# A change to a kernel

A Trainium2 kernel in raw Bass. Each change is traced through the code before it is run; then its result is given, and at the end why.

## The inputs

From the reference program:

~~~python
D_MODEL = 2048
BATCH = 1
SEQ = 256
DEPTH = 1
HEAD_DIM = 128
N_HEADS_A = 8
N_HEADS_B = 8
D_A = N_HEADS_A * HEAD_DIM
D_B = N_HEADS_B * HEAD_DIM
D_MIX = D_A + D_B
IDX_HEADS = 16
IDX_DIM = 64
DSA_TOPK_MAX = 256
MOBA_BLOCK = 256
MOBA_TOPK_MAX = 3
DSA_Q_CHUNK = 64
MOBA_Q_CHUNK = 16
RMS_EPS = 1e-6
NEG_INF = -1e30
COL_WIDTHS = [D_A, D_A, D_A, D_A,
              IDX_HEADS * IDX_DIM, IDX_DIM, IDX_HEADS,
              D_B, D_B, D_B, D_B]
D_IN = sum(COL_WIDTHS)
COL_SPLITS = [int(s) for s in np.cumsum(COL_WIDTHS)[:-1]]
D_MIX_2 = D_MODEL
RWKV_HEAD = 64
RWKV_WIDTH = D_MIX_2 // 2
RWKV_HEADS = RWKV_WIDTH // RWKV_HEAD
DECAY_LORA = 64
AAA_LORA = 64
GATE_LORA = 160
GN_EPS = 64e-5
QK_NOPE = 128
QK_ROPE = 64
V_HEAD = 128
MLA_WIDTH = D_MIX_2 - RWKV_WIDTH
MLA_HEADS = MLA_WIDTH // V_HEAD
Q_LORA = 512
KV_LORA = 512
ROPE_THETA = 10000.0
Q_BLOCK = 128
D_FF = 5632
CONV_W = 3
NORM_EPS = 1e-6
NEG_INF_2 = -1e30
D_IN_2 = sum(IN_SPLITS)
def setup_inputs(seed=0):
    out = dict(first_inputs(seed))
    for name, value in second_inputs(seed + 1).items():
        if name != "x":
            out[name + "_2"] = value
    return out
def setup_inputs(seed=0):
    import zlib
    import numpy as np
    out = dict(_drawn_inputs(seed))
    spreads = {}
    factors = {'b_ada': 5.589,
     'g_norm': 4.218,
     'q_norm_a': 8.0,
     'k_norm_a': 8.0,
     'k_norm_idx': 5.782,
     'q_norm_b': 8.0,
     'k_norm_b': 8.0,
     'rwkv_w2_2': 64.0,
     'rwkv_k_k_2': 27.481,
     'rwkv_gn_w_2': 16.184,
     'rwkv_gn_b_2': 45.61,
     'mla_q_norm_g_2': 8.0,
     'mla_kv_norm_g_2': 5.574,
     'ffn_conv_b_2': 27.61,
     'rwkv_k_a_2': 5.085,
     'rwkv_r_k_2': 3.729,
     'ffn_norm_g_2': 7.636}
    for name, (base, spread) in spreads.items():
        noise = np.random.default_rng([zlib.crc32(name.encode()), seed]).standard_normal(out[name].shape)
        drawn = base * np.exp(spread * noise) if base else spread * noise
        out[name] = jnp.asarray(drawn.astype(out[name].dtype))
    for name, factor in factors.items():
        out[name] = (out[name] * factor).astype(out[name].dtype)
    return out
~~~

## The kernel

This version passes the check below. Parts that the changes do not touch are left out, as marked.

~~~python
from contextlib import ExitStack
import numpy as np
import concourse.bass as bass
from concourse import mybir
F32 = mybir.dt.float32
F32R = mybir.dt.float32r
I32 = mybir.dt.int32
ALU = mybir.AluOpType
ACT = mybir.ActivationFunctionType
AX_X = mybir.AxisListType.X
ds = bass.ds
P = 128
L = 256
TT = L // P
D = 2048
KT = D // P
DH = 128
HEADS = 8
D_A = HEADS * DH
IDX_HEADS, IDX_DIM, TOPK = 16, 64, 64
IDX_COL = 4 * D_A
KW_COL = IDX_COL + IDX_HEADS * IDX_DIM
KW = IDX_DIM + IDX_HEADS
B_COL = KW_COL + KW
EPS = 1e-6
NEG = -1e30
SPAN = P + L
NSLOT = 4
PK = 4
PIECES = KT // PK
CH = 512
# ... lines 32 to 64 left out
class Chain:
    def __init__(self, eng, sem):
        self.eng, self.sem, self.n, self.i, self.per = eng, sem, 0, None, 0
    def value(self):
        return self.n if self.i is None else self.i * self.per + self.n
    def mark(self, ins):
        ins.then_inc(self.sem, 1)
# ... lines 72 to 78 left out
    def enter(self, i, per):
        self.i, self.per, self.start = i, per, self.n
    def leave(self, times):
        assert self.n - self.start == self.per, (self.n - self.start, self.per)
        self.n, self.i = self.start + self.per * times, None
class Steps:
    def __init__(self, sem, names):
        self.sem, self.names, self.at = sem, names, 0
    def mark(self, ins, name):
        assert self.names[self.at % len(self.names)] == name, (self.names[self.at % len(self.names)], name)
        self.at += 1
        ins.then_inc(self.sem, 1)
    def wait(self, eng, name, step):
        eng.wait_ge(self.sem, step * len(self.names) + (self.names.index(name) + 1))
def build(nc, a, out):
    ctx = ExitStack()
    with ctx:
        def sb(name, *shape, dt=F32):
            return ctx.enter_context(nc.sbuf_tensor(name, [P, *shape], dt))
        def sem(name):
            return ctx.enter_context(nc.semaphore(name))
        BANK = [ctx.enter_context(nc.psum_tensor(f"bank{i}", [P, 512], F32)) for i in range(8)]
# ... lines 101 to 105 left out
        WR = sb("WR", 4096, NSLOT, PK * CH)
        WL = sb("WL", 4096, NSLOT, PK * CH, dt=F32R)
        WH = sb("WH", 12288, 2, PK * CH, dt=F32R)
        HX = sb("HX", 16384, 2, KT, L, dt=F32R)
        HH, HL = HX[:, 0], HX[:, 1]
        CW = sb("CW", 16384, KT, 32)
# ... lines 112 to 120 left out
        slope = sb("slope", 27072, 2 * HEADS)
# ... lines 122 to 125 left out
        def at(off, *shape):
            n = int(np.prod(shape))
            assert off + n <= ARENA, (off, n)
            v = arena[:, off:off + n]
            used[0] = off + n
            if len(shape) == 1:
                return v
            names = "abcd"[:len(shape)]
            return v.rearrange(f"p ({' '.join(names)}) -> p {' '.join(names)}",
                               **{m: s for m, s in zip(names[1:], shape[1:])})
# ... lines 136 to 139 left out
        cs = small[:, 48:64]
# ... lines 141 to 155 left out
        V1 = at(0, 2, TT, D_A)
        Z1 = at(4096, 2, TT, D_A)
        QT = at(8192, 2, HEADS, L)
        KTT = at(12288, 2, HEADS, L)
        XN = at(8192, TT, D)
# ... lines 161 to 165 left out
        Pr = at(17664, 2, SPAN)
        PTs = at(18432, 2, SPAN)
# ... lines 168 to 170 left out
        KB = at(22688, 2, L)
        relu = at(23200, 2, CH)
        score = at(24224, SPAN)
# ... lines 174 to 180 stand in the diff
        group_col = ident[:].rearrange("p (g m) -> p g m", m=32)[:, :, 0]
        ones = level0T
        wo_tmp = at(10752, 2, CH)
# ... lines 184 to 193 left out
        QN = at(13696, HEADS, L)
        KN = at(15744, HEADS, L)
# ... lines 196 to 207 left out
        XN2 = at(13696, TT, D)
# ... lines 209 to 232 left out
        RK = WR[:, 2, :].rearrange("p (f n) -> p f n", f=8)
# ... lines 234 to 255 left out
        XN3 = at(16384, TT, D)
        fg_row = at(20480, D)
        hf4 = at(0, 2, 2, L)
        AH = sb("AH", 27088 + 22576, 2, PK, L, dt=F32R)
        AL = sb("AL", 27088 + 13872, 2, PK, L, dt=F32R)
        piece_in = [sem(f"piece_in{s}") for s in range(NSLOT)]
        piece_done = sem("piece_done")
# ... lines 263 to 266 left out
        rows_clear, consts_set = sem("rows_clear"), sem("consts_set")
        pool_chain, dve_chain_s, act_chain_s = sem("pool_chain"), sem("dve_chain"), sem("act_chain")
        colsT_ready, cols_ready = sem("colsT_ready"), sem("cols_ready")
# ... lines 270 to 275 stand in the diff
        ki_var, ki_rstd, kix_ready, kixT_ready, kb_ready = map(sem, ["ki_var", "ki_rstd", "kix_ready", "kixT_ready", "kb_ready"])
        idx_ready, relu_ready, relu_used = sem("idx_ready"), sem("relu_ready"), sem("relu_used")
        chunk_out, head_var, head_rstd, head_normed, headT_ready, headT_taken = map(
            sem, ["chunk_out", "head_var", "head_rstd", "head_normed", "headT_ready", "headT_taken"])
# ... lines 280 to 283 left out
        row_took, bgate_in, c_in, cT_ready, x_scaled = map(sem, ["row_took", "bgate_in", "c_in", "cT_ready", "x_scaled"])
        x_updated = sem("x_updated")
        stored = sem("stored")
        hi_ready, lo_ready, ht_ready, a_ready, c_wide = map(
            sem, ["hi_ready", "lo_ready", "ht_ready", "a_ready", "c_wide"])
# ... lines 289 to 312 left out
        def attention_pe(pe, heads, base, qk, v, Pr, PTs, beside=lambda h: None):
# ... lines 314 to 324 left out
            for h in range(heads):
# ... lines 326 to 328 left out
                for n, c0 in enumerate((0, P, 2 * P)):
                    last = pe.transpose(BANK[2 + h % 2][:, n * P:(n + 1) * P], Pr[:, h % 2, c0:c0 + P], ident[:])
# ... lines 331 to 338 left out
                pt = PTs[:, h % 2]
                pe.matmul(o[:, 0:DH], pt[:, 0:P], v(h, 0), start=True, stop=True)
                pe.matmul(o[:, DH:2 * DH], pt[:, P:2 * P], v(h, 0), start=True, stop=False)
                pe.matmul(o[:, DH:2 * DH], pt[:, 2 * P:3 * P], v(h, 1), start=False, stop=True) \
                    .then_inc(out_ready, 1)
        def attention_act(act, heads, base, S_sb, Pr, PTs, beside=lambda h: None):
            def exps(h):
# ... lines 346 to 348 left out
                for t, (c0, w) in enumerate(((0, P), (P, L))):
                    act.activation(Pr[:, h % 2, c0:c0 + w], S_sb[:, h % 2, c0:c0 + w], ACT.Exp,
                                   bias=nmax[:, 2 * h + t:2 * h + t + 1],
                                   accum_out=rowsum[:, 2 * h + t:2 * h + t + 1]).then_inc(probs_ready, 1)
            def turn(h):
# ... lines 354 to 356 left out
                act.activation(PTs[:, h % 2, :], BANK[2 + h % 2][:, 0:SPAN], ACT.Copy).then_inc(probsT_taken, 1)
# ... lines 358 to 364 left out
        def attention_dve(dve, own, heads, base, bias, coef, emit, S_sb, beside=lambda h: None):
# ... lines 366 to 376 left out
            def finish(h):
# ... lines 378 to 380 left out
                for t in range(TT):
                    emit(h, t, BANK[6 + h % 2][:, t * DH:(t + 1) * DH],
# ... lines 383 to 394 left out
        ACT_RKV = 38
        n_ada = 0
# ... lines 397 to 404 stand in the diff
        n_low = n_c + 3 * PIECES
        n_uq = n_low + 2
        n_ukv = n_uq + 4
        n_g2 = n_ukv + 4
        n_wo2 = n_g2 + 2
# ... lines 410 to 416 stand in the diff
                   [((0, 256), 1, (256, 512)), ((256, 320), 2, (0, 64))]]
        def width_of(n):
            if n == n_kw:
                return P
            if n_c <= n < n_low:
                return C_WIDTH[(n - n_c) // PIECES]
            if n_wag <= n < n_wag + PIECES:
                return 3 * P
            return CH
        def tiles_of(n):
            return KT if n == n_kw else PK
        def nth(n):
            return n - sum(whole(m) for m in range(n))
        n_end = n_dn + 4 * (FT // PK)
# ... lines 431 to 461 left out
        def view(tensor, at_slot, width, k=PK):
# ... lines 463 to 466 left out
        def _(sp):
            def load(n, src, width, k=PK, shift=0):
                if n >= NSLOT or not isinstance(shift, int):
                    sp.wait_ge(piece_done, shift + (n - NSLOT + 1))
                sp.dma_start(view(WR, n % NSLOT, width, k), src).then_inc(piece_in[n % NSLOT], 16)
            def chunk(n, w, c0, width, shift=0):
                for q in range(PIECES):
                    src = w[q * PK * P:(q + 1) * PK * P, ds(c0, width)]
                    load(n + q, src.rearrange("(k p) n -> p k n", p=P), width, shift=shift)
            w_ada, w_in, w_out = a["w_ada"][0], a["w_in"][0], a["w_out"][0]
            def ada_row(n, k, c0):
                if n >= NSLOT:
                    sp.wait_ge(piece_done, n - NSLOT + 1)
                sp.dma_start(WR[:, n % NSLOT, :], w_ada[k * P:(k + 1) * P, c0:c0 + D]).then_inc(piece_in[n % NSLOT], 16)
            for k in range(NSLOT):
                ada_row(n_ada + k, k, D)
            sp.wait_ge(rows_clear, 1)
            for name, _ in PARAMS:
# ... lines 485 to 489 left out
                if name == "rwkv_mu_2":
                    for r0, rn, c0, w in ((0, 26, 0, P), (26, 1, 26 * P, 32)):
                        sp.dma_start(rows[row + r0:row + r0 + rn, g, 0:w],
                                      v[c0:c0 + rn * w].rearrange("(a n) -> a n", a=rn)).then_inc(params_in, 16)
                else:
                    sp.dma_start(rows[row:row + r, g, :], v.rearrange("(a n) -> a n", n=P)).then_inc(params_in, 16)
            for tap in range(3):
                g, row, r = VEC[f"conv{tap}"]
                sp.dma_start(rows[row:row + r, g, :],
                              a["ffn_conv_w_2"][0, tap, :].rearrange("(a n) -> a n", n=P)).then_inc(params_in, 16)
            sp.dma_start(kin_g, a["k_norm_idx"][0:1, :].to_broadcast([P, IDX_DIM])).then_inc(params_in, 16)
            for k in range(NSLOT, KT):
                ada_row(n_ada + k, k, D)
            for k in range(KT):
                ada_row(n_ada + KT + k, k, 0)
# ... lines 505 to 514 stand in the diff
            with sp.Fori(0, 6) as i:
                chunk(n_rkv, w_in2, i * CH, CH, shift=i * PIECES)
            chunk(n_wag, w_in2, WAG_COL, 3 * P)
            for j in range(3):
                chunk(n_c + PIECES * j, w_in2, CQ_COL + sum(C_WIDTH[:j]), C_WIDTH[j])
            def low_rank(n, name, p0, r0, r):
                sp.wait_ge(piece_done, n - NSLOT + 1)
                sp.dma_start(WR[p0:p0 + r, n % NSLOT, 0:RW], a[name][0, r0:r0 + r, :]).then_inc(piece_in[n % NSLOT], 16)
            low_rank(n_low, "rwkv_w2_2", 0, 0, 64)
            low_rank(n_low + 1, "rwkv_a2_2", 64, 0, 64)
            for n, w, width in ((n_uq, w_uq, 2 * (DH + ROPE)), (n_ukv, w_ukv, 4 * DH)):
                for j in range(4):
                    load(n + j, w[:, j * width:(j + 1) * width].rearrange("(k p) n -> p k n", p=P), width)
            low_rank(n_g2, "rwkv_g2_2", 0, 0, P)
            low_rank(n_g2 + 1, "rwkv_g2_2", 0, P, 32)
            for m, (c, q) in enumerate(WO2_ORDER):
                if m == 1:
                    sp.wait_ge(bonus_ready, 4)
                elif m == 2:
                    sp.wait_ge(y_sum, 1)
                src = a["w_out_2"][0][q * PK * P:(q + 1) * PK * P, c * CH:(c + 1) * CH]
                load(n_wo2 + m, src.rearrange("(k p) n -> p k n", p=P), CH)
            with sp.Fori(0, FF // CH) as i:
                for j, w in enumerate(("ffn_w_gate_2", "ffn_w_up_2")):
                    chunk(n_gu + PIECES * j, a[w][0], i * CH, CH, shift=i * (2 * PIECES))
            wd = a["ffn_w_down_2"][0]
            with sp.Fori(0, FT // PK) as i:
                for c in range(4):
                    src = wd[ds(i * (PK * P), PK * P), c * CH:(c + 1) * CH]
                    load(n_dn + c, src.rearrange("(k p) n -> p k n", p=P), CH, shift=i * PIECES)
            for s in range(2):
                for t in range(TT):
                    sp.wait_ge(fin_ready, TT * s + t + 1)
                    o = slice(s * D // 2, (s + 1) * D // 2)
                    sp.dma_start(out[0, t * P:(t + 1) * P, o], XN3[:, t, o]).then_inc(stored, 16)
            sp.wait_ge(stored, 16 * 2 * TT)
        @block.gpsimd
        def _(pool):
            own = Chain(pool, pool_chain)
            pool.memset(rows[:, :, :], 0.0).then_inc(rows_clear, 1)
            own.link(pool.memset(ones, 1.0))
# ... lines 556 to 567 left out
            for h in range(2 * HEADS):
                pool.memset(slope[:, h:h + 1], float(np.float32(2.0 ** (-8.0 * (h % HEADS + 1) / HEADS)))) \
# ... lines 570 to 573 left out
                    low_part(pool, n, s, more, lo_ready)
            def lows(first, end):
                with pool.Fori(0, (end - first) // PIECES) as i:
# ... lines 577 to 584 stand in the diff
            own.link(pool.memset(head_ones, 0.0))
            own.link(pool.affine_select(out=I2, in_=I2, compare_op=ALU.not_equal, fill=1.0, base=0,
                                        pattern=[[-1, N]], channel_multiplier=1))
# ... lines 588 to 593 left out
            R_, K_, V_ = RKV[:, 0:8], RKV[:, 8:16], RKV[:, 16:24]
            pool.wait_ge(rw_small_took, 16)
            pool.wait_ge(piece_done, n_low)
# ... lines 597 to 606 left out
            pool.wait_ge(piece_done, n_g2)
# ... lines 608 to 610 left out
            for f in range(8):
                ins = pool.tensor_scalar(RK[:, f, :], RK[:, f, :], col("rwkv_r_k_2", f), None, ALU.mult)
            ins.then_inc(rk_ready, 1)
            pool.wait_ge(rk_ready, 1)
            pool.wait_ge(piece_done, n_g2)
            pool.wait_ge(kk_ready, 1)
            def fold(dst, src):
                own.link(pool.tensor_tensor(dst, src[:, 0:N], src[:, N:2 * N], ALU.add))
# ... lines 619 to 640 left out
            def below_level(m, s, c):
                if c >= 1:
                    P_.wait(pool, f"T{m}_{s}", c - 1)
                L_.mark(pool.tensor_tensor(LM[s][m - 1], LBr[c % 2][s][:, :, 1, :],
                                           level[m].unsqueeze(1).to_broadcast([P, 4, N]), ALU.mult), f"M{m}_{s}")
# ... lines 646 to 670 left out
        def _(pe):
# ... lines 672 to 677 left out
            def done(k, last, pk=PK):
                if k == pk // 2 - 1:
                    last.then_inc(half_done, 1)
                elif k == pk - 1:
                    last.then_inc(piece_done, 1)
# ... lines 683 to 728 left out
            def ada_piece(n, k, bank):
                arrived(n)
                for g in range(4):
                    o = slice(32 * g, 32 * g + 32)
                    last = pe.matmul(bank[o, :], CW[:, k, :], WR[:, n % NSLOT, g * CH:(g + 1) * CH], start=k == 0,
                                     stop=k == KT - 1)
                last.then_inc(piece_done, 1)
            def mod_cols(m):
                pe.wait_ge(row_took, m + 1)
# ... lines 738 to 741 left out
            def to_feature(src, g, first, base, scaled=False):
# ... lines 743 to 745 left out
                for f in range(2):
                    for t in range(TT):
                        o = bank[:, f * L + t * P:f * L + (t + 1) * P]
                        x = src[:, t, (2 * g + f) * P:(2 * g + f + 1) * P]
# ... lines 750 to 752 left out
            def all_to_feature(src, kt, first, base):
                for g in range(kt // 2):
                    to_feature(src, g, first, base)
# ... lines 756 to 764 left out
            pe.transpose(BANK[7][:, 0:KT], c_rows[0:KT, :], ident[0:KT, 0:KT]).then_inc(cT_ready, 1)
            pe.wait_ge(c_wide, 1)
            for k in range(KT // 2):
                ada_piece(n_ada + k, k, BANK[0])
# ... lines 769 to 775 left out
            for k in range(KT // 2, KT):
                ada_piece(n_ada + k, k, BANK[0])
            for k in range(KT):
                ada_piece(n_ada + KT + k, k, BANK[1])
# ... lines 780 to 782 left out
            feat_chunk(n_kw, 0, P, begin=taken(0), pk=KT)
            feat_chunk(n_qi, 1, CH)
# ... lines 785 to 788 left out
            feat_chunk(n_qi + PIECES, 0, CH)
# ... lines 790 to 796 left out
            for j in range(8):
                for t in range(TT):
                    s = 2 * j + t
                    w = (t + 1) * P
                    if s >= 2:
# ... lines 802 to 814 stand in the diff
                                    h = 2 * g + f
# ... lines 816 to 850 stand in the diff
            turn_x(1)
            def rkv_chunk(i, j, **kw):
# ... lines 853 to 857 left out
            with pe.Fori(1, 3) as i:
# ... lines 859 to 861 left out
            wide_chunk(n_wag, 0, 3 * P)
# ... lines 863 to 871 left out
            arrived(n_low)
            arrived(n_low + 1)
            for g in range(4):
                for f in range(2):
                    for q in range(2):
                        rows_ = slice(64 * q, 64 * q + 64)
                        last = pe.matmul(BANK[4 * q + g][:, f * L:(f + 1) * L],
                                         WR[rows_, (n_low + q) % NSLOT, (2 * g + f) * P:(2 * g + f + 1) * P],
# ... lines 880 to 882 left out
                else:
                    last.then_inc(piece_done, 2)
# ... lines 885 to 891 left out
            for part, (n, stride) in enumerate(((n_uq, 192), (n_uq + 2, 192), (n_ukv, 256), (n_ukv + 2, 256))):
# ... lines 893 to 911 left out
                for m in range(2):
# ... lines 913 to 918 left out
                    last.then_inc(piece_done, 1)
# ... lines 920 to 931 left out
            def gate_rank(g):
# ... lines 933 to 948 left out
                else:
                    last.then_inc(piece_done, 2)
# ... lines 951 to 961 left out
            pe.wait_ge(out_taken, 6 * HEADS)
# ... lines 963 to 1140 left out
        def _(act):
            own = Chain(act, act_chain_s)
            act.dma_start(c_rows[0:KT, :], a["c"][0].rearrange("(a n) -> a n", n=P)).then_inc(c_in, 16)
            for t in range(TT):
                act.dma_start(X[:, t, :], a["x"][0, t * P:(t + 1) * P, :]).then_inc(x_in, 16)
            def high(n, more=0):
                act.wait_ge(piece_in[n % NSLOT], more * (16 // NSLOT) + 16 * (n // NSLOT + 1))
                for s in range(2):
                    if nth(n) >= 2 or not isinstance(more, int):
                        if s == 0:
                            act.wait_ge(half_done, more + (nth(n) - 1))
                        else:
                            act.wait_ge(piece_done, more + (SPLIT[nth(n) - 2] + 1))
                    w = (s, width_of(n), tiles_of(n))
                    act.activation(half(WH, nth(n) % 2, *w), half(WR, n % NSLOT, *w), ACT.Copy).then_inc(hi_ready, 1)
# ... lines 1156 to 1160 left out
            def read_chunk(n, pair, dsts, func=ACT.Copy, more=0, width=CH, parts=P):
                act.wait_ge(piece_done, more + (n + PIECES))
# ... lines 1163 to 1165 left out
            act.activation(cs, BANK[7][:, 0:KT], ACT.Silu).then_inc(cs_ready, 1)
# ... lines 1167 to 1171 left out
            for g in range(8):
                act.wait_ge(xT_ready, g + 1)
                act.activation(xT[:, 2 * g:2 * g + 2, :].rearrange("p f n -> p (f n)"), BANK[4 + g % 2][:, :],
                               ACT.Copy).then_inc(xT_taken, 2)
            for m in range(2):
                act.wait_ge(piece_done, n_ada + KT * (m + 1))
                act.activation(mod_row[:, m, :], BANK[m][:, :], ACT.Copy).then_inc(row_took, 1)
            high(n_kw)
            high(n_qi)
            def take_feature(dsts, base, gains=None):
                for g in range(len(dsts) // 2):
                    act.wait_ge(xT_ready, base + g + 1)
                    for f in range(2):
                        k = 2 * g + f
                        act.activation(dsts[k], BANK[4 + (base + g) % 2][:, f * L:(f + 1) * L], ACT.Copy,
                                       scale=gains[k] if gains else 1.0).then_inc(xT_taken, 1)
            def take_split(hf, groups, base, ht, n, gains=None, biases=None):
                for g in range(groups):
# ... lines 1190 to 1194 left out
                    for f in range(2):
                        k = 2 * g + f
                        src = BANK[4 + (base + g) % 2][:, f * L:(f + 1) * L]
                        if biases:
                            ins = act.activation(hf[:, g % 2, f, :], src, ACT.Identity, bias=biases[k], scale=gains[k])
                        else:
                            ins = act.activation(hf[:, g % 2, f, :], src, ACT.Copy, scale=gains[k] if gains else 1.0)
                        ins.then_inc(xT_taken, 1)
                high(n + 3)
            act.wait_ge(mod_ready, 1)
            for k in range(KT):
                act.activation(xT[:, k, :], xT[:, k, :], ACT.Identity, bias=mod[:, k:k + 1],
                               scale=gs[:, k:k + 1]).then_inc(x_scaled, 1)
            high(n_qi + 1)
            act.wait_ge(piece_done, n_kw + 1)
            act.activation(KIT, BANK[0][:, 0:L], ACT.Copy).then_inc(kiT_taken, 1)
            rest_then_next(n_qi)
            act.wait_ge(ki_ready, 1)
            for t in range(TT):
                act.activation(KI[:, t, :], BANK[6][:, t * P:t * P + KW], ACT.Copy).then_inc(act_took, 1)
            for j in range(2):
                if j == 1:
                    high(n_qi + PIECES + 2)
                    act.wait_ge(ki_var, 1)
                    sqrt_of(krstd, krstd).then_inc(ki_rstd, 1)
                    for q in (3, 4, 5):
                        high(n_qi + PIECES + q)
                read_chunk(n_qi + PIECES * j, (1 + j) % 2, [QI[:, 4 * j + 2 * t:4 * j + 2 * t + 2, :].rearrange(
                    "p a n -> p (a n)") for t in range(TT)])
            act.wait_ge(kixT_ready, 1)
            act.activation(KB.rearrange("p a n -> p (a n)"), BANK[6][:, :], ACT.Copy).then_inc(kb_ready, 1)
# ... lines 1226 to 1232 left out
            for b in range(2):
                more = b * (8 * PIECES)
                for j in range(8):
                    n, pair = n_br + PIECES * j, (j + 1) % 2
# ... lines 1237 to 1239 left out
                        act.wait_ge(head_var, b * 4 + j)
                        hr = hrstd[:, 8 * ((j - 1) % 2):8 * ((j - 1) % 2) + 8]
                        sqrt_of(hr, hr).then_inc(head_rstd, 1)
# ... lines 1243 to 1248 stand in the diff
                        read_chunk(n, pair, [stage[:, j % 2, t, :] for t in range(TT)], more=more)
                    elif j < 6:
                        read_chunk(n, pair, [V1[:, ds(b, 1), t, (j - 4) * CH:(j - 3) * CH].rearrange("p o n -> p (o n)")
# ... lines 1252 to 1255 left out
                    if 1 <= j <= 4:
                        c = j - 1
                        act.wait_ge(headT_ready, b * 4 + c + 1)
                        dst = QT if c < 2 else KTT
                        for g in range(2):
                            h = 4 * (c % 2) + 2 * g
# ... lines 1262 to 1273 stand in the diff
            take_split(hf1, 8, 8, 8, n_wo)
            def squares(c, junk, base):
                for t in range(TT):
# ... lines 1277 to 1282 left out
            for c in range(4):
                rest_then_next(n_wo + PIECES * c, rest=c > 0)
# ... lines 1285 to 1291 left out
            take_split(hf2, 8, 16, 16, n_rkv, [col("attn_norm_g_2", k) for k in range(KT)])
# ... lines 1293 to 1297 left out
            rest_then_next(n_wag)
            for j in range(3):
                rest_then_next(n_c + PIECES * j, following=j < 2)
                act.wait_ge(piece_done, n_c + PIECES * (j + 1))
                for t in range(TT):
                    for (b0, b1), which, (c0, c1) in C_PARTS[j]:
                        dst = KPE[:, t, :] if which == 2 else CQ[:, 2 * which + t, c0:c1]
                        ins = act.activation(dst, BANK[4 + 2 * ((1 + j) % 2) + t][:, b0:b1], ACT.Copy)
                    ins.then_inc(act_took, 1)
# ... lines 1307 to 1313 left out
            def low_rank_out(r):
                if r % 4 < 3:
                    act.wait_ge(rw_small, r % 4 + 1)
                else:
                    act.wait_ge(piece_done, n_low + 2)
# ... lines 1319 to 1334 left out
            scale = float(DH + ROPE) ** -0.5
            for part in range(4):
                dst, o = (QN, KN)[part // 2], 4 * (part % 2)
                act.wait_ge(lora_ready, part + 1)
                for t in range(TT):
                    act.activation(dst[:, o + 2 * t:o + 2 * t + 2, :].rearrange("p a n -> p (a n)"), BANK[t][:, :],
                                   ACT.Copy, scale=scale if part < 2 else 1.0).then_inc(act_took, 1)
                act.wait_ge(piece_done, n_uq + 2 * (part + 1))
                for t in range(TT):
# ... lines 1344 to 1346 left out
                    else:
                        act.activation(VM[:, t, (part - 2) * CH:(part - 1) * CH], BANK[2 + t][:, :],
                                       ACT.Copy).then_inc(act_took, 1)
# ... lines 1350 to 1365 left out
            def gate_out(g):
# ... lines 1367 to 1370 left out
                else:
                    act.wait_ge(piece_done, n_wo2)
                act.activation(G[:, 2 * g:2 * g + 2, :].rearrange("p f n -> p (f n)"), BANK[g % 2][:, :],
                               ACT.Copy).then_inc(g_copied, 1)
# ... lines 1375 to 1377 left out
            for g in range(4):
                act.wait_ge(xT_ready, 31 + g + 1)
                act.activation(YMT[:, 2 * g:2 * g + 2, :].rearrange("p f n -> p (f n)"), BANK[4 + (31 + g) % 2][:, :],
                               ACT.Copy).then_inc(xT_taken, 2)
# ... lines 1382 to 1410 left out
            for g in range(4):
                act.activation(HH[:, 8 + 2 * g:10 + 2 * g, :], YMT[:, 2 * g:2 * g + 2, :], ACT.Copy).then_inc(y_hi, 1)
# ... lines 1413 to 1418 left out
            sqrt_of(y_wide.rearrange("p t f (h m) -> p (t f h) m", h=2),
                    y_scale.unsqueeze(2).to_broadcast([P, 4 * NP_, N])).then_inc(y_rstd_sq, 1)
# ... lines 1421 to 1434 left out
            act.dma_start(fg_row, a["final_norm_g_2"].rearrange("(o n) -> o n", o=1).to_broadcast([P, D])).then_inc(fg_in, 16)
# ... lines 1436 to 1453 left out
        def _(dve):
# ... lines 1455 to 1458 left out
            def norm_dve(q):
# ... lines 1460 to 1464 left out
                inverse_mean(rstd, ss, D).then_inc(var_ready, 1)
# ... lines 1466 to 1475 left out
            def spread_c():
                dve.tensor_copy(CW[:, :, :], cs.unsqueeze(2).to_broadcast([P, KT, 32])).then_inc(c_wide, 1)
# ... lines 1478 to 1487 left out
            for b in range(2):
                own.mark(dve.tensor_scalar(qgain[:, b:b + 1], col(("q_norm_a", "q_norm_b")[b]), float(DH) ** -0.5, None, ALU.mult))
                own.mark(dve.tensor_copy(qgain[:, 2 + b:3 + b], col(("k_norm_a", "k_norm_b")[b])))
            def add_bias(m, at_col):
                by_block = lambda v: v.rearrange("p (g j) -> p j g", g=4)
                dve.wait_ge(mod_cols_ready, m + 1)
                return dve.tensor_tensor(by_block(mod[:, at_col:at_col + KT]),
                                         BANK[2 + m][:, 0:KT].rearrange("p (j g) -> p j g", g=4),
                                         by_block(col("b_ada", at_col, KT)), ALU.add)
            own.link(add_bias(0, KT))
            own.link(dve.tensor_scalar(gs, mod[:, KT:2 * KT], 1.0, None, ALU.add))
            own.link(dve.tensor_tensor(gs, gs, col("g_norm", 0, KT), ALU.mult))
            add_bias(1, 0).then_inc(mod_ready, 1)
            for g in range(8):
                k = slice(2 * g, 2 * g + 2)
# ... lines 1503 to 1517 left out
            for s in range(16):
# ... lines 1519 to 1522 left out
                for f in range(2):
# ... lines 1524 to 1527 left out
                    else:
                        ins = dve.scalar_tensor_tensor(out=sc, in0=r, scalar=wt, in1=sc, op0=ALU.mult, op1=ALU.add)
                        if f == 1:
                            ins.then_inc(relu_used, 1)
                            dve.wait_ge(relu_used, s + 1)
                        else:
                            own.link(ins)
# ... lines 1535 to 1545 left out
            for t, (c0, w) in enumerate(halves):
# ... lines 1547 to 1553 left out
                own.link(dve.tensor_tensor_scan(run, wk, eq, 0.0, ALU.mult, ALU.add))
                own.link(dve.scalar_tensor_tensor(out=eq, in0=run, scalar=need[:, t:t + 1], in1=eq,
                                                  op0=ALU.is_le, op1=ALU.mult))
# ... lines 1557 to 1565 stand in the diff
                    dve.wait_ge(act_took, b * 16 + 6 + 2 * (j + 1))
                    own.link(dve.tensor_tensor(sq, flat, flat, ALU.mult))
                    hs, hr = hss[:, 8 * (j % 2):8 * (j % 2) + 8], hrstd[:, 8 * (j % 2):8 * (j % 2) + 8]
                    own.link(dve.tensor_reduce(hs, sq.rearrange("p (g n) -> p g n", n=DH), AX_X, ALU.add))
                    inverse_mean(hr, hs, DH).then_inc(head_var, 1)
                    dve.wait_ge(head_rstd, b * 4 + j + 1)
                    for g in range(8):
# ... lines 1573 to 1581 stand in the diff
                return dve.scalar_tensor_tensor(out=z, in0=o, scalar=inv, in1=z, op0=ALU.mult, op1=ALU.mult)
# ... lines 1583 to 1602 stand in the diff
                                               gate_row[:, c * CH:(c + 1) * CH], ALU.mult))
                    dve.tensor_tensor(xc, xc, wo_tmp[:, t, :], ALU.add).then_inc(x_updated, 1)
            norm_dve(1)
# ... lines 1606 to 1637 left out
            with dve.Fori(0, 3) as i:
                own.enter(i, 4)
                for j in range(2):
                    dve.wait_ge(piece_done, i * (2 * PIECES) + (n_rkv + PIECES * (j + 1)))
# ... lines 1642 to 1650 left out
                own.leave(3)
            dve.wait_ge(piece_done, n_wag + PIECES)
# ... lines 1653 to 1662 left out
            def rotate(dst, src, t, heads, emit=None):
                sn = ang[:, 0, t, :].unsqueeze(1).to_broadcast([P, heads, 32])
                cn = ang[:, 1, t, :].unsqueeze(1).to_broadcast([P, heads, 32])
                tmp = [rope_tmp[:, i, 0:heads * 32].rearrange("p (h n) -> p h n", n=32) for i in range(4)]
                lo, hi = src[:, :, 0:32], src[:, :, 32:64]
# ... lines 1668 to 1683 left out
            R_, K_, V_ = RKV[:, 0:8], RKV[:, 8:16], RKV[:, 16:24]
            fl = lambda v: v.rearrange("p f n -> p (f n)")
            own.link(dve.tensor_scalar(one_ka, col("rwkv_k_a_2", 0, 8), -1.0, 1.0, ALU.mult, ALU.add))
            dve.wait_ge(piece_done, n_low)
            for f in range(8):
                ins = dve.tensor_scalar(KKn[:, f, :], K_[:, f, :], col("rwkv_k_k_2", f), None, ALU.mult)
            ins.then_inc(kk_raw, 1)
# ... lines 1691 to 1804 left out
            for c in range(4):
                dve.wait_ge(piece_done, n_wo2 + WO2_END[c])
# ... lines 1807 to 1826 left out
            def gate_up(i):
                dve.wait_ge(piece_done, i * (2 * PIECES) + (n_gu + PIECES))
# ... lines 1829 to 1849 left out
                dve.wait_ge(piece_done, i * (2 * PIECES) + (n_gu + 2 * PIECES))
# ... lines 1851 to 1864 left out
            with dve.Fori(0, 4) as i:
                own.enter(i, 2)
                for g in (2, 3):
                    down_lows(g - 1, i * 2)
                    dve.wait_ge(piece_done, i * (2 * PIECES) + (n_dn + PIECES * (g - 1)))
# ... lines 1870 to 1872 left out
            dve.wait_ge(piece_done, n_dn + PIECES * 9)
            split_hidden(10)
            down_lows(10)
            for c in range(4):
                dve.wait_ge(piece_done, n_end - 3 + c)
# ... lines 1878 to 1907 left out
~~~

## The check

Each version is built for the chip and then run in the instruction-level simulator with its race detector on. The run must end, and the outputs must be finite and agree with the reference within bounds. A version can fail by a data race, a semaphore race, a deadlock, NaN or inf, wrong values, a read of memory that it has not written, or a refusal by the build. The simulator fills memory that was never written with NaN and refuses most reads of bytes that still belong to an earlier tile.

## Change 1, to the kernel above

~~~diff
--- before.py
+++ after.py
@@ -174,7 +174,8 @@
         work = at(24608, SPAN)
         kin_g = at(24992, IDX_DIM)
         mod_row = at(4096, 2, CH)
-        gate_sum = at(19200, CH)
+        gate_w = [at(o, D) for o in (2048, 10240, 14336)]
+        gate_sum = at(6144, D)
         xT = at(0, KT, L)
         c_rows = at(16896, P)
         gate_row = at(19968, D)
@@ -270,6 +271,8 @@
         cs_ready = sem("cs_ready")
         mod_ready, mod_cols_ready = sem("mod_ready"), sem("mod_cols_ready")
         gate_ready, gate_took = sem("gate_ready"), sem("gate_took")
+        gate_in = [sem(f"gate_in{s}") for s in range(3)]
+        gate_used = sem("gate_used")
         ssq_ready, var_ready, rstd_ready, xn_ready = sem("ssq_ready"), sem("var_ready"), sem("rstd_ready"), sem("xn_ready")
         xT_ready, xT_taken = sem("xT_ready"), sem("xT_taken")
         kiT_taken, ki_ready = sem("kiT_taken"), sem("ki_ready")
@@ -397,8 +400,7 @@
         n_kw = n_ada + 2 * KT
         n_qi = n_kw + 1
         n_br = n_qi + 2 * PIECES
-        n_gate = n_br + 16 * PIECES
-        n_wo = n_gate + KT
+        n_wo = n_br + 16 * PIECES
         n_rkv = n_wo + 4 * PIECES
         n_wag = n_rkv + 6 * PIECES
         n_c = n_wag + PIECES
@@ -410,7 +412,7 @@
         n_gu = n_wo2 + 4 * PIECES
         n_dn = n_gu + 2 * (FF // CH) * PIECES
         def whole(n):
-            return n < n_kw or n_gate <= n < n_wo or n_low <= n < n_wo2
+            return n < n_kw or n_low <= n < n_wo2
         C_WIDTH = (384, 384, 320)
         C_PARTS = [[((0, 384), 0, (0, 384))],
                    [((0, 128), 0, (384, 512)), ((128, 384), 1, (0, 256))],
@@ -505,10 +507,19 @@
             load(n_kw, w_in[:, KW_COL:KW_COL + P].rearrange("(k p) n -> p k n", p=P), P, KT)
             for j in range(2):
                 chunk(n_qi + PIECES * j, w_in, IDX_COL + j * CH, CH)
-            with sp.Fori(0, 2) as b, sp.Fori(0, 8) as j:
-                chunk(n_br, w_in, b * B_COL + j * CH, CH, shift=b * (8 * PIECES) + j * PIECES)
-            for k in range(KT):
-                ada_row(n_gate + k, k, 2 * D)
+            def gate_rows(k):
+                if k >= 3:
+                    sp.wait_ge(gate_used, k - 2)
+                sp.dma_start(gate_w[k % 3], w_ada[k * P:(k + 1) * P, 2 * D:3 * D]).then_inc(gate_in[k % 3], 16)
+            for j in range(8):
+                for q in range(PIECES):
+                    n = n_br + j * PIECES + q
+                    src = w_in[q * PK * P:(q + 1) * PK * P, j * CH:(j + 1) * CH]
+                    load(n, src.rearrange("(k p) n -> p k n", p=P), CH)
+                    if 2 <= j and 3 * (j - 2) + q < KT and q < 3:
+                        gate_rows(3 * (j - 2) + q)
+            with sp.Fori(0, 8) as j:
+                chunk(n_br + 8 * PIECES, w_in, B_COL + j * CH, CH, shift=j * PIECES)
             with sp.Fori(0, 4) as i:
                 chunk(n_wo, w_out, i * CH, CH, shift=i * PIECES)
             w_in2, w_uq, w_ukv = a["w_in_2"][0], a["mla_w_uq_2"][0], a["mla_w_ukv_2"][0]
@@ -577,8 +588,7 @@
                     for q in range(PIECES):
                         low(first + q, i * PIECES)
             low(n_kw)
-            lows(n_qi, n_gate)
-            lows(n_wo, n_wag)
+            lows(n_qi, n_wag)
             for n in range(n_wag, n_low):
                 low(n)
             own.link(pool.memset(I2, 0.0))
@@ -802,13 +812,23 @@
                         pe.wait_ge(relu_ready, s - 1)
                     pe.matmul(BANK[4 + t][:, 0:2 * w].rearrange("p (a n) -> p a n", a=2), QI[:, j, t * P:(t + 1) * P], KB[:, :, 0:w],
                               start=True, stop=True).then_inc(idx_ready, 1)
-            with pe.Fori(0, 2) as b:
+            def gate_spread(g):
+                o = slice(g * CH, (g + 1) * CH)
+                pe.matmul(BANK[4 + g][:, :], ones, gate_sum[:, o], start=True, stop=True).then_inc(gate_ready, 1)
+            for b in range(2):
                 for j in range(8):
+                    if b == 1 and j == 1:
+                        pe.wait_ge(gate_used, KT)
+                        pe.wait_ge(headT_taken, 8)
+                        for g in range(4):
+                            gate_spread(g)
                     pe.wait_ge(act_took, b * 16 + 6 + 2 * j - 2)
                     tok_chunk(n_br + PIECES * j, (j + 1) % 2, CH, more=b * (8 * PIECES))
                     if 1 <= j <= 4:
                         c = j - 1
                         pe.wait_ge(head_normed, b * 4 + c + 1)
+                        if b == 1 and c < 2:
+                            pe.wait_ge(gate_took, 2 * (c + 1))
                         for g in range(2):
                             for f in range(2):
                                 for t in range(TT):
@@ -816,35 +836,20 @@
                                     last = pe.transpose(BANK[4 + 2 * (c % 2) + g][:, f * L + t * P:f * L + (t + 1) * P],
                                                         stage[:, c % 2, t, h * P:(h + 1) * P], ident[:])
                         last.then_inc(headT_ready, 1)
-            pe.wait_ge(c_wide, 2)
             pe.wait_ge(act_took, ACT_RKV)
-            def gate_piece(h):
-                ada_piece(n_gate + h, h, BANK[0])
             attention_pe(pe, 2 * HEADS, 0,
                          lambda h, t: [(QT[:, h // HEADS, h % HEADS, t * P:(t + 1) * P],
                                         KTT[:, h // HEADS, h % HEADS, 0:(t + 1) * P])],
-                         lambda h, k: V1[:, h // HEADS, k, (h % HEADS) * DH:(h % HEADS + 1) * DH], Pr, PTs,
-                         gate_piece)
+                         lambda h, k: V1[:, h // HEADS, k, (h % HEADS) * DH:(h % HEADS + 1) * DH], Pr, PTs)
             pe.wait_ge(out_taken, 4 * HEADS)
             def turn_y(g):
                 to_feature(Z1[:, g // 4], g % 4, 4, 8 + g // 4 * 4)
-            def gate_chunk(g):
-                o = slice(32 * g, 32 * g + 1)
-                if g >= 2:
-                    pe.wait_ge(gate_took, g - 1)
-                pe.matmul(BANK[6 + g % 2][:, :], ones[o, :], gate_sum[o, :], start=True, stop=True).then_inc(gate_ready, 1)
             turn_y(0)
             turn_y(1)
-            pe.wait_ge(row_took, 3)
-            gate_chunk(0)
-            gate_chunk(1)
             for c in range(4):
                 if c >= 2:
                     pe.wait_ge(x_updated, 2 * (c - 1))
                 tok_chunk(n_wo + PIECES * c, c % 2, CH, **(dict(begin=taken(8, turn_y)) if c == 0 else {}))
-                if c == 0:
-                    gate_chunk(2)
-                    gate_chunk(3)
             pe.wait_ge(xn_ready, 4)
             turn_x = lambda g: to_feature(X, g, 4, 16, scaled=True)
             turn_x(0)
@@ -1243,6 +1248,8 @@
                     if b == 0 or j < 7:
                         high(n + 4, more)
                         high(n + 5, more)
+                    if b == 0 and j == 1:
+                        act.dma_start(gate_row, a["b_ada"][0:1, 2 * D:3 * D].to_broadcast([P, D])).then_inc(bgate_in, 16)
                     if j < 4:
                         if j >= 2:
                             act.wait_ge(headT_ready, b * 4 + (j - 1))
@@ -1262,12 +1269,7 @@
                             act.activation(dst[:, ds(b, 1), h:h + 2, :].rearrange("p o a n -> p (o a n)"),
                                            BANK[4 + 2 * (c % 2) + g][:, :], ACT.Copy,
                                            scale=qgain[:, ds(b + (0 if c < 2 else 2), 1)]).then_inc(headT_taken, 1)
-            act.wait_ge(piece_done, n_gate)
-            act.dma_start(gate_row, a["b_ada"][0:1, 2 * D:3 * D].to_broadcast([P, D])).then_inc(bgate_in, 16)
             def gate_then_high(h):
-                if h == 2 * HEADS - 1:
-                    act.wait_ge(piece_done, n_gate + KT)
-                    act.activation(gate_sum, BANK[0][:, :], ACT.Copy).then_inc(row_took, 1)
                 if h >= 2 * HEADS - 2:
                     high(n_wo + h - (2 * HEADS - 2))
             attention_act(act, 2 * HEADS, 0, S_sb, Pr, PTs, gate_then_high)
@@ -1557,9 +1559,24 @@
                 own.link(dve.tensor_tensor(gt, gt, eq, ALU.add))
                 own.link(dve.tensor_scalar(gt, gt, -1.0, -NEG, ALU.add, ALU.mult))
                 own.link(dve.tensor_tensor(gt, gt, causal_dist[:, c0:c0 + w], ALU.add))
-            with dve.Fori(0, 2) as b:
-                own.enter(b, 12)
+            def gate_add(k):
+                dve.wait_ge(gate_in[k % 3], 16 * (k // 3 + 1))
+                w = cs[:, k:k + 1]
+                ins = (dve.tensor_scalar(gate_sum, gate_w[k % 3], w, None, ALU.mult) if k == 0 else
+                       dve.scalar_tensor_tensor(out=gate_sum, in0=gate_w[k % 3], scalar=w, in1=gate_sum,
+                                                op0=ALU.mult, op1=ALU.add))
+                ins.then_inc(gate_used, 1)
+                dve.wait_ge(gate_used, k + 1)
+            def add_gate(g):
+                dve.wait_ge(gate_ready, g + 1)
+                o = gate_row[:, g * CH:(g + 1) * CH]
+                dve.tensor_tensor(o, o, BANK[4 + g][:, :], ALU.add).then_inc(gate_took, 1)
+            for b in range(2):
                 for j in range(4):
+                    if b == 1 and j == 1:
+                        dve.wait_ge(bgate_in, 16)
+                        for g in range(4):
+                            add_gate(g)
                     s = stage[:, j % 2]
                     flat = s.rearrange("p t n -> p (t n)")
                     sq = square.rearrange("p t n -> p (t n)")
@@ -1573,9 +1590,9 @@
                         v = s[:, g // 4, (g % 4) * DH:(g % 4 + 1) * DH]
                         last = dve.tensor_scalar(v, v, hr[:, g:g + 1], None, ALU.mult)
                     last.then_inc(head_normed, 1)
-                own.leave(2)
-            dve.wait_ge(piece_done, n_gate)
-            spread_c()
+                    if b == 0:
+                        for k in range(3 * j, 3 * j + 3 if j < 3 else KT):
+                            gate_add(k)
             def emit(h, t, o, inv):
                 b, hh = h // HEADS, h % HEADS
                 z = Z1[:, b, t, hh * DH:(hh + 1) * DH]
@@ -1583,20 +1600,10 @@
             attention_dve(dve, own, 2 * HEADS, 0,
                           lambda h: bias_a if h < HEADS else causal_dist,
                           lambda h: slope[:, h:h + 1], emit, S_sb)
-            dve.wait_ge(bgate_in, 16)
-            def add_gate(g):
-                dve.wait_ge(gate_ready, g + 1)
-                o = gate_row[:, g * CH:(g + 1) * CH]
-                dve.tensor_tensor(o, o, BANK[6 + g % 2][:, :], ALU.add).then_inc(gate_took, 1)
-            add_gate(0)
-            add_gate(1)
             ht_split(hf1, 8, 8, 0)
             for c in range(4):
-                if c == 1:
-                    add_gate(2)
-                    add_gate(3)
                 dve.wait_ge(piece_done, n_wo + PIECES * (c + 1))
-                dve.wait_ge(gate_took, c + 1)
+                dve.wait_ge(gate_took, 4)
                 for t in range(TT):
                     xc = X[:, t, c * CH:(c + 1) * CH]
                     own.link(dve.tensor_tensor(wo_tmp[:, t, :], BANK[2 * (c % 2) + t][:, :],
~~~

### Trace

1. Hunks in order.
 - Arena: adds `gate_w` at 2048, 10240 and 14336; `gate_sum` moves from 19200 (512 wide) to 6144 (2048 wide).
 - Semaphores: adds `gate_in[0..2]` and `gate_used`.
 - Numbering: `n_gate` goes, so `n_wo = n_br + 64`; `whole` follows.
 - SP: the first branch is unrolled with `gate_rows` mixed in; the second is a Fori over 8.
 - Pool: `lows(n_qi, n_wag)` is one loop.
 - PE: the b loop is unrolled; `gate_spread` goes to BANK[4..7] at b=1, j=1; the old gate pieces and chunks go.
 - ACT: the `gate_row` DMA moves to b=0, j=1; the copy into `gate_sum` goes.
 - DVE: the b loop is unrolled with `gate_add` and `add_gate`; `spread_c` and the late adds go.

2. Arena ranges. V1 is 0..4096, Z1 4096..8192, QT 8192..12288, KTT 12288..16384. So `gate_w` is V1[b=1], QT[b=1] and KTT[b=1], each exactly 2048 words, and `gate_sum` is Z1[b=1]. Nothing grows: the highest new end is 16384, within the arena. Other printed tenants are xT (0..4096), XN (8192..12288) and mod_row (4096..5120).

3. Is the first gate row loaded over live data? `gate_rows(0)` follows `load(n_br+8)`, which waits `piece_done >= n_br+5`. By then PE has finished chunk j=0 and one piece of j=1. Its index matmuls and the transposes of X precede these in its queue, and matmuls complete in program order. xT was split into HH and HL before any feature chunk could finish. One opening remains: this wait says nothing about DVE's top-k selection, which may still be running. Its printed buffers are `score` at 24224 and `work` at 24608, clear of all three. The homes of `run`, `eq`, `stage` and `square` are left out.

4. Slot reuse. Row k waits `gate_used >= k-2`, meaning add k-3 is complete. k=3 waits for 1 and reuses slot 0 after add 0; k=15 waits for 13 and reuses slot 0 after add 12. Each slot has its own semaphore, and `gate_add(k)` waits `16*(k//3+1)`: 16 for k=0, 48 for k=6, 96 for k=15. Slot 0 takes k=0,3,6,9,12,15, six loads, 96. One DMA per slot is in flight, which meets the Trainium skill's rule on DMA engines of one semaphore per in-flight slot.

5. Are all 16 rows loaded? j=2 gives 0..2, j=3 gives 3..5, j=4 gives 6..8, j=5 gives 9..11, j=6 gives 12..14, j=7 gives 15 only. DVE adds 0..2, 3..5, 6..8, then 9..15. The sets agree.

6. Can SP and DVE wait on each other? At k=3 SP has loaded through n_br+12 and wants add 0. DVE reaches it after normalising j=0, which needs `head_rstd` from ACT's j=1; the printed `high(n+4)` and `high(n+5)` there reach n_br+9, already loaded. At k=6 SP has loaded n_br+16; add 3 needs ACT's j=2, which reaches n_br+13. At k=9, loaded n_br+20; add 6 needs ACT's j=3, n_br+17. At k=12, loaded n_br+24; add 9 needs ACT's j=4, n_br+21. In the other direction, DVE waiting for row 2 needs `load(n_br+10)`, hence piece_done n_br+7, the end of PE's j=1 chunk, which waits for none of the adds. `head_normed` is incremented before the adds, so PE's transposes also proceed. No cycle appears.

7. The arithmetic. `cs[p,k]` is the silu of c[k*128+p], and row p of `w_ada[k*P:(k+1)*P, 2D:3D]` is its weight row. The add sums over k per partition; a matmul with `ones` as stationary operand sums over partitions and repeats the result on all 128. `memset(ones, 1.0)` fills the whole view, and the former `ones[o, :]` with a full-bank output shows 128 columns. Each output is 512 fp32, one bank. `cs` was still read by the removed `spread_c` after these loops, so it survives there. The DVE add is SBUF with one [P,1] scalar, all starting at partition 0, and each add waits for its own predecessor through `gate_used`, which the Vector engine page requires for a same-engine read after write.

8. PSUM. PE waits `gate_used >= 16` and `headT_taken >= 8`; b=0 gives four chunks of two increments, 8, so ACT has drained banks 4..7. `tok_chunk` uses banks 0..3. DVE reads bank 4+g only after `gate_ready >= g+1`. Then c=0 writes banks 4 and 5 after `gate_took >= 2`, and c=1 writes 6 and 7 after 4. c=2 and c=3 follow in queue order. No bank is shared between engines at once, and `start=True` on closed groups harms nothing.

9. Does this point hang? DVE at b=1, j=1 waits for `gate_ready`. PE issues the spreads before its j=1 chunk, needing only b=0's adds and ACT's b=0 turns. DVE has already finished j=0 of b=1, so `head_normed` 5 is available to PE. `bgate_in` comes from ACT's b=0. This closes.

10. Who later overwrites the borrowed halves? QT[1] is written after `headT_ready` 5, which follows `head_normed` 5, raised by DVE after all 16 adds. KTT[1] follows the same chain. V1[1] is written at ACT's b=1, j=4, after `head_var` of b=1, also after the adds. Z1[1] is written by DVE in attention, after it waited for all four `gate_ready`, so PE has read `gate_sum`.

11. `gate_row` 19968..22016 is now filled at b=0, j=1, far earlier. Its DMA follows `high(n+5)` = n_br+9, which waits for piece n_br+7, so PE's index reads are complete; KB at 22688 and relu at 23200 are outside. Whether the omitted `stage` or `square` lies in 19968..22016, or `square` in 6144..8192, cannot be read here. Printed code decides neither.

12. Removed waits. PE's `c_wide` 2 and `row_took` 3 go together with their increments. The DVE wait on `piece_done, n_gate` also ordered DVE after PE's last branch work; attention's score results come from PE after that work in its queue, so this order survives wherever DVE consumes them. In the output projection `dve.wait_ge(gate_took, 4)` is met by four adds.

13. Numbering. Sixteen removed pieces are a multiple of NSLOT, so slots keep phase. SP's second loop waits `j*4 + n_br+32-3` at its start, correct. Pool's loop covers 112 pieces, 28 trips, all split pieces with consecutive numbers. `high(n_wo)` at h=14 needs its load, which waits `piece_done n_br+61`, reached before attention.
 DVE's chain leaves its loop mode, and plain counting reaches the same total.

14. Weighing. No printed line yields a cycle, a lost order or a wrong sum. The riskiest access is the early `gate_w` DMA into the b=1 halves, closed by `piece_done >= n_br+5` at its start and by `head_normed` at its end. The residual risk is an omitted scratch buffer under `gate_sum`, `gate_w` or the early `gate_row`, which would show as a race or wrong values. The forecast is a pass.

Verdict before the run: it passes the check (chance of passing: 72 in 100).

### Result

The version passed the check. It also gave the right result on a Trainium2 chip.

## Why change 1 passed

A near version failed with a data race:

~~~text
PsumBankConflict: PSUM bank conflict (core 0): PE WRITE(bank4) and the earlier DVE READ(bank4) both use PSUM bank 4, partitions 0-31, and nothing orders them: the earlier instruction is DVE instruction #202 and engine PE is only synchronized with DVE instructions through #201.
Prior Instruction I-11544 : DVE TensorTensor wait:S[gate_ready]>=1 out=[dt.float32@arena_62_set+19968:[[25600, 128], [1, 512]]] in=[dt.float32@arena_62_set+19968:[[25600, 128], [1, 512]], dt.float32@bank4_set:[[512, 128], [1, 512]]] op=AluOpType.add  update:S[gate_took]++1
[cut]
~~~

From that version to this one:

~~~diff
--- before.py
+++ after.py
@@ -823,6 +823,4 @@
                         for g in range(4):
                             gate_spread(g)
-                    if b == 1 and j in (2, 3):
-                        pe.wait_ge(gate_took, 2 * (j - 1))
                     pe.wait_ge(act_took, b * 16 + 6 + 2 * j - 2)
                     tok_chunk(n_br + PIECES * j, (j + 1) % 2, CH, more=b * (8 * PIECES))
@@ -830,4 +828,6 @@
                         c = j - 1
                         pe.wait_ge(head_normed, b * 4 + c + 1)
+                        if b == 1 and c < 2:
+                            pe.wait_ge(gate_took, 2 * (c + 1))
                         for g in range(2):
                             for f in range(2):
~~~

The easiest place to break is bank reuse on PE at b=1, j=1. `gate_spread` fills BANK[4..7], DVE's `add_gate` reads them, and in the same trip the c=0 transposes write BANK[4] and BANK[5]. `pe.wait_ge(head_normed, b * 4 + c + 1)` asks for 5, which DVE raises at its j=0, before `add_gate(0)`, so it orders nothing against the adds. What does is `if b == 1 and c < 2: pe.wait_ge(gate_took, 2 * (c + 1))`: 2 before c=0 (banks 4, 5) and 4 before c=1 (banks 6, 7).

The near version put those waits at `j in (2, 3)`, but c = j - 1, so at j=1 none stood before the c=0 transposes. Its message fits: DVE instruction #202 waits `S[gate_ready]>=1`, reads bank4 and updates `gate_took`, while PE is synchronized with DVE only through #201. The message does not print the PE instruction; it is likely the first c=0 transpose.

The rule that two engines may not touch one bank and quadrant at once comes from the message and from the Trainium skill's PSUM page. That page reports an error status and wrong data on the chip; the near version on a chip: not run.

The trace in hindsight. Step 8 decided it: "c=0 writes banks 4 and 5 after `gate_took >= 2`, and c=1 writes 6 and 7 after 4". Step 14 ranked the `gate_w` loads as riskiest instead, while the near version broke at the banks of step 8.

Step 6 is false in "`piece_done` n_br+7, the end of PE's j=1 chunk". A value of n_br+7 means three of the four j=1 pieces; the end is n_br+8. The conclusion stands.

Step 10 is incomplete where it says "Z1[1] is written by DVE in attention". The printed `emit` also reads `z` as `in1`, so Z1[1] is filled before attention, in lines left out, likely by ACT at b=1, j=6 and 7. If so, `read_chunk` there waits for `piece_done` of chunks that follow the spreads in PE's queue, so PE has read `gate_sum` by then and the conclusion stands.

Step 2's list of other printed tenants is short: `wo_tmp` (10752..11776) lies in `gate_w[1]`, and `QN`, `KN` and `XN2` overlap `gate_w[2]`. Their printed uses come after the adds.

Steps 3 and 11 left open where `run`, `eq`, `stage` and `square` lie; step 12 leaned on attention code that is partly left out. The pass settles that no harmful overlap shows in the simulator, and the chip run that its result there was right.

To carry over. When a bank is lent to another matmul in the middle of a loop, check that PE's next write to it, in the same trip, is ordered after the reader's read, as here by `gate_took`. A semaphore raised before that read does not order it.
